# A change to a kernel

A Trainium2 kernel in raw Bass. Each change is traced through the code before it is run; then its result is given, and at the end why.

## The inputs

From the reference program:

~~~python
D_MODEL = 1024
BATCH = 1
SEQ = 256
DEPTH = 2
N_A = DEPTH // 2
N_B = DEPTH - N_A
CONV_W = 3
N_HEADS = 8
HEAD_DIM = D_MODEL // N_HEADS
BLOCK = 256
TOPK = 3
Q_CHUNK = 32
ROT_DIM = HEAD_DIM // 4
ROPE_THETA = 500000.0
MEM_LEN = 256
MEM_HEADS = 4
MEM_HEAD_DIM = D_MODEL // MEM_HEADS
D_FF = ((8 * D_MODEL + 3 * 256 - 1) // (3 * 256)) * 256
EPS = 1e-6
DEPTH_2 = 1
DN_HEADS = 8
DN_HEAD_DIM = 128
DN_WIDTH = DN_HEADS * DN_HEAD_DIM
CONV_K = 5
CHUNK = 64
MLA_HEADS = 8
Q_LORA = 512
KV_LORA = 256
NOPE_DIM = 128
ROPE_DIM = 64
V_DIM = 128
QK_DIM = NOPE_DIM + ROPE_DIM
MLA_WIDTH = MLA_HEADS * V_DIM
ROPE_THETA_2 = 10000.0
Q_BLOCK = 128
N_EXPERTS = 16
CAPACITY_FACTOR = 2
D_EXPERT = 1024
N_BRANCHES = 2
N_MOD = 6
IN_SPLITS = (3 * DN_WIDTH,
             DN_WIDTH,
             2 * DN_HEADS,
             2 * DN_HEADS,
             Q_LORA,
             KV_LORA,
             ROPE_DIM,
             N_BRANCHES * D_MODEL)
N_IN = sum(IN_SPLITS)
def setup_inputs(seed=0):
    out = dict(first_inputs(seed))
    for name, value in second_inputs(seed + 1).items():
        if name != "x":
            out[name + "_2"] = value
    return out
def setup_inputs(seed=0):
    import zlib
    import numpy as np
    out = dict(_drawn_inputs(seed))
    spreads = {}
    factors = {'norm_mem': 8.0,
     'norm_memkv': 8.0,
     'norm_ffn': 3.278,
     'norm_final': 2.714,
     'kv_norm': 8.0,
     'b_mod_2': 4.165,
     'g_mix_2': 5.612,
     'a_log_2': 2.745,
     'dn_o_gain_2': 8.0,
     'q_gain_2': 8.0,
     'w_uq_2': 3.131,
     'kv_gain_2': 8.0,
     'g_ffn_2': 5.005}
    for name, (base, spread) in spreads.items():
        noise = np.random.default_rng([zlib.crc32(name.encode()), seed]).standard_normal(out[name].shape)
        drawn = base * np.exp(spread * noise) if base else spread * noise
        out[name] = __import__('jax').numpy.asarray(drawn.astype(out[name].dtype))
    for name, factor in factors.items():
        out[name] = (out[name] * factor).astype(out[name].dtype)
    return out
~~~

## The kernel

This version passes the check below. Parts that the changes do not touch are left out, as marked.

~~~python
import math
import concourse.bass as bass
import numpy as np
from concourse import mybir
ALU = mybir.AluOpType
ACT = mybir.ActivationFunctionType
F32 = mybir.dt.float32
F32R = mybir.dt.float32r
I32 = mybir.dt.int32
AX_X = mybir.AxisListType.X
P = 128
EPS = 1e-6
RING = 4
# ... lines 14 to 16 left out
BANK = 512
SEQ = 256
D = 1024
KT = D // P
# ... lines 21 to 38 left out
class Queue:
    def __init__(self, sem, chain):
        self.sem, self.n, self.ops = sem, 0, []
        self.chain, self.links = chain, 0
    def do(self, fn, *after):
        self.n += 1
        def run(e):
            for sem, value in after:
                e.wait_ge(sem, value)
            fn(e).then_inc(self.sem, 1)
        self.ops.append(run)
        return (self.sem, self.n)
    def raw(self, fn):
        self.ops.append(fn)
class Chain:
    def __init__(self, e, sem, base):
        self.e, self.sem, self.base, self.k = e, sem, base, 0
    def link(self, ins):
        self.k += 1
        ins.then_inc(self.sem, 1)
        self.e.wait_ge(self.sem, self.base + self.k)
    def link_but_one(self, ins, last=False):
        self.k += 1
        ins.then_inc(self.sem, 1)
        if self.k > 1:
            self.e.wait_ge(self.sem, self.base + self.k - (0 if last else 1))
def build(nc, A, out):
    sbuf_at = {}
    top = [0]
    def place(name, shape, dt, offset=None):
        size = 4 * int(np.prod(shape[1:]))
        if offset is None:
            offset = top[0]
            top[0] += (size + 31) // 32 * 32
        sbuf_at[name] = offset
        return nc.alloc_sbuf_tensor_at(name, list(shape), dt, offset=BASE + offset)
    BASE = (nc.sbuf_base + 63) // 64 * 64
    S = {n: nc.alloc_semaphore(n) for n in (
# ... lines 77 to 79 left out
    raw_in = [nc.alloc_semaphore(f"raw_in{s}") for s in range(RING)]
# ... lines 81 to 86 left out
    G = bank[:4]
    X = bank[4:]
# ... lines 89 to 92 left out
    ident = place("ident", [P, P], F32)
# ... lines 94 to 108 left out
    F0 = top[0]
# ... lines 110 to 123 left out
    def finish(rows_done, rows):
        stored = nc.alloc_semaphore("stored")
# ... lines 126 to 155 left out
        (dst, src), = parts
# ... lines 157 to 161 left out
    def load_chunks(n, source, base, beside=None):
        def run(e):
            def one(c, u):
                slot = (base + u) % RING
                m = base + c
                e.wait_ge(S["chunk_used"], m + 1)
# ... lines 168 to 177 left out
    def hi_split(e, m, slot):
# ... lines 179 to 181 left out
        e.wait_ge(S["chunk_used"], m + 1)
        w = width_of(m)
        e.activation(whi[slot][:, 0:w], raw[slot][:, 0:w], ACT.Copy).then_inc(S["hi_ready"], 1)
    def lo_split(e, m, slot):
        e.wait_ge(S["hi_ready"], m + 1)
        e.wait_ge(S["chunk_used"], m + 1)
# ... lines 188 to 193 left out
    def gemm(n, source, pe_chunk, act_chunk=None, dve_chunk=None, ready=(), act_ready=(),
# ... lines 195 to 208 left out
        def run_pe(e):
            for sem, value in ready:
                if (sem, value) not in tiles_of:
                    e.wait_ge(sem, value)
            def one(c, u):
                slot = (base + u) % RING
                first = isinstance(c, int) and c == 0
# ... lines 216 to 223 left out
                pe_chunk(e, c, (u + b0) % RING, slot).then_inc(S["chunk_used"], 1)
# ... lines 225 to 233 left out
        def runner(split, chunk, waits, sem, evbase, links, chain):
            def run(e):
                def one(c, u):
                    splits(e, c, u, split)
                    if chunk is not None:
                        if isinstance(c, int) and c == 0:
                            for s_, v_ in waits:
                                e.wait_ge(s_, v_)
                        e.wait_ge(S["chunk_used"], RING + base + c + 1)
                        ch = Chain(e, chain[0], chain[1] + c * links)
                        chunk(e, c, (u + b0) % RING, ch).then_inc(sem, 1)
                        assert ch.k == links, (ch.k, links)
                if chunk is not None and n >= 2 * RING:
                    for s_, v_ in waits:
                        e.wait_ge(s_, v_)
# ... lines 249 to 261 left out
    def chunk_in_parts(source, parts, bk=None, act_chunk=None, dve_chunk=None, act_ready=(), dve_ready=(), dve_links=0, by_dve=False, split_at=0, beside=None, apart=False):
# ... lines 263 to 282 left out
        def run_last(e):
            parts[-1](e, bk, slot).then_inc(S["chunk_used"], 1)
        def run_act(e):
            for w in act_ready:
                e.wait_ge(*w)
            e.wait_ge(S["chunk_used"], RING + base + 1)
            act_chunk(e, 0, bk, None).then_inc(S["act_evac"], 1)
        def run_dve(e):
            for w in dve_ready:
                e.wait_ge(*w)
            e.wait_ge(S["chunk_used"], RING + base + 1)
# ... lines 294 to 297 left out
        for i, part in enumerate(parts[1:-1], 1):
# ... lines 299 to 323 left out
    def fm_chunk(bh, bl, width=256, kts=KT):
        fs = width // P
# ... lines 326 to 354 left out
    def fm_part(bh, bl, f, ks=range(KT), width=256):
        def part(e, u, slot):
# ... lines 357 to 363 left out
        return part
    def tm_part(bh, bl, t, ks=range(KT), width=256):
        def part(e, u, slot):
            xs = slice(t * P, (t + 1) * P)
# ... lines 368 to 374 left out
        return part
    def tm_pairs(bh, bl, pairs, width=256):
        def part(e, u, slot):
            for t, k in pairs:
                xs = slice(t * P, (t + 1) * P)
# ... lines 380 to 385 left out
        return part
# ... lines 387 to 389 left out
    def copy_tm(dst, width=256, first=0):
        return lambda e, c, u, ch: e.activation(
            dst[:, :, bass.ds(first + c * width, width)],
            G[u][:, 0:TT * width].rearrange("p (t n) -> p t n", t=TT), ACT.Copy)
    def add_tm(dst, width=256):
# ... lines 395 to 401 left out
    vat, r = {}, 0
    for n_, k_ in VROWS:
        vat[n_] = r
# ... lines 405 to 411 stand in the diff
    mix_in = nc.alloc_semaphore("first_gain_in")
    x_in = nc.alloc_semaphore("x_in")
    pos_in = nc.alloc_semaphore("positions_in")
    ang = place("ang", [P, 4, SEQ], F32, offset=sbuf_at["a_hi"] + 16384)
    pos_f = place("pos_f", [P, 2, SEQ], F32, offset=sbuf_at["a_hi"] + 20480)
    angles = place("angles", [P, 4, SEQ], F32, offset=sbuf_at["a_lo"] + 16384)
    pos_i = place("pos_i", [P, 2, SEQ], I32, offset=sbuf_at["a_lo"] + 20480)
# ... lines 419 to 422 left out
    def load_vectors(e):
        for n_, k_ in VROWS[1:]:
            src = A[n_]
            flat = src.rearrange(" ".join("abc"[:len(src.shape)]) + " -> (" + " ".join("abc"[:len(src.shape)]) + ")")
            e.dma_start(vrow[vat[n_]:vat[n_] + k_, 0, :], flat.rearrange("(k p) -> k p", p=P)).then_inc(misc, 16)
        w5 = A["conv_w_2"][0].rearrange("w (k p) -> (w k) p", p=P)
# ... lines 429 to 435 stand in the diff
    MISC = (misc, 16 * (len(VROWS) + 4))
    t_ones = pool.do(lambda e: e.memset(ones[:, :], 1.0))
    t_nh = pool.do(lambda e: e.memset(neg_half[:, :], -0.5))
    t = pool.do(lambda e: e.memset(eps[:, :], EPS))
    t_eps = pool.do(lambda e: e.memset(eps[:, 0:1], 128 * EPS), t)
    pool.do(lambda e: e.memset(ident[:, :], 0.0))
    t = pool.do(lambda e: e.memset(swap1[:, :], 0.0))
    t_id = pool.do(lambda e: e.affine_select(out=ident[:, :], in_=ident[:, :], compare_op=ALU.not_equal,
# ... lines 444 to 452 left out
    for n_ in range(4):
        dve.raw(lambda e, n_=n_: e.memset(small[:, 164 + n_:165 + n_], 0.0).then_inc(S["chunk_used"], 1))
    act.do(lambda e: e.activation(small[:, 160:161], neg_half[:, 0:1], ACT.Square), t_nh)
    for n_ in range(4):
        dve.raw(lambda e, n_=n_: e.memset(small[:, 179 + n_:180 + n_], 0.0).then_inc(S["act_evac"], 1))
        dve.raw(lambda e, n_=n_: e.memset(small[:, 168 + n_:169 + n_], 0.0).then_inc(S["dve_evac"], 1))
        dve.raw(lambda e, n_=n_: e.memset(small[:, 172 + n_:173 + n_], 0.0).then_inc(S["lo_ready"], 1))
    xfree = {0: None, 1: None, 2: None, 3: None}
# ... lines 461 to 463 left out
    def rstd_rows(src, ready, width, half=None, by_act=False):
# ... lines 465 to 467 left out
        a_ = dve.do(lambda e: e.tensor_tensor_reduce(
# ... lines 469 to 472 left out
        t = dve.do(lambda e: e.tensor_scalar(rs, ss, 1.0 / width, EPS, ALU.mult, ALU.add), a_, b_)
# ... lines 474 to 488 left out
    def turn_rows(src, ready, by_pair=None):
# ... lines 490 to 501 left out
    def split_features(toks, gain, free, into=None, behind=None):
# ... lines 503 to 631 left out
        tp = softmax(0, ts)
# ... lines 633 to 651 left out
        xfree[0] = xfree[1] = t_soft[heads - 1]
# ... lines 653 to 669 left out
    KEEP = F0 + 43072
    MW = D // 4
    cw = place("cw", [P, KT, 64], F32, offset=F0 + 41024)
    csil = place("csil", [P, KT], F32, offset=KEEP + 256)
    mrow = place("mrow", [P, MW], F32, offset=KEEP + 288)
    bcol = place("bcol", [P, 48], F32, offset=KEEP + 1312)
    bpair = place("bpair", [P, 16], F32, offset=KEEP + 1504)
    xgain, xbias = small[:, 140:148], small[:, 148:156]
    mod_used = nc.alloc_semaphore("mod_used")
    side_in = [nc.alloc_semaphore(f"mod_in{s}") for s in range(RING)]
# ... lines 680 to 682 left out
    def mod_load(v_, j):
        n_ = MOD_ORDER.index(v_)
        def load(e):
            if n_:
                e.wait_ge(mod_used, 4 * (n_ - 1) + j + 1)
            e.dma_start(side[j][:, :, :], A["w_mod_2"][0].rearrange("(k p) n -> p k n", p=P)
                        [:, 2 * j:2 * j + 2, v_ * D:(v_ + 1) * D]).then_inc(side_in[j], 16)
        return load
    def modulate(v_, j):
        n_ = MOD_ORDER.index(v_)
# ... lines 693 to 708 left out
                t = dve.do(lambda e: e.tensor_tensor(mrow[:, :], mrow[:, :], G[3][:, 0:MW], ALU.add), done, t_mod["row"])
# ... lines 710 to 712 left out
    mem_in = nc.alloc_semaphore("mem_in")
# ... lines 714 to 716 left out
    for t_ in range(TT):
# ... lines 718 to 721 left out
    def unread_identity(n):
        def run(e):
            e.wait_ge(*t_id)
            for _ in range(n):
                e.matmul(G[2][:, 0:P], ident[:, :], ident[:, :], start=True, stop=True)
        pe.raw(run)
    unread_identity(8)
    t = pe.do(lambda e: e.transpose(G[3][:, 0:16], vrow[0:16, 0, :], ident[0:16, 0:16]), (mix_in, 16), t_id)
# ... lines 730 to 738 left out
    for j in range(2):
        tp_ = pool.do(lambda e, j=j: e.tensor_copy(pos_f[:, j, :], pos_i[:, j, :]), (pos_in, 48))
        t = pool.do(lambda e, j=j: e.tensor_scalar(ang[:, 0, :], pos_f[:, j, :], invf[:, j:j + 1], None, ALU.mult), tp_, t)
        for q, shift in ((0, 0.25), (1, 0.0)):
# ... lines 743 to 745 left out
            for part, (a_, b_) in zip((TP1, TP2, TP3), ((0, 2), (2, 3), (3, 2))):
                t = pool.do(lambda e, p_=part, b_=b_: e.tensor_scalar(ang[:, b_, :], ang[:, 1, :], -p_, None, ALU.mult), t)
                t = pool.do(lambda e, a_=a_, b_=b_: e.tensor_tensor(ang[:, b_, :], ang[:, b_, :], ang[:, a_, :], ALU.add), t)
# ... lines 749 to 752 left out
    def copy_bc(first):
        return lambda e, c, u, ch: e.activation(bc_flat[:, (first + c) * BANK:(first + c + 1) * BANK], G[u][:, :], ACT.Copy)
    gemm(4, cols(W), fm_chunk(h_hi, h_lo), act_chunk=copy_bc(0), ready=[th])
    sp.raw(load_vectors)
    sp.raw(load_mem)
    V0 = X[0]
# ... lines 759 to 772 stand in the diff
    mem_rows = norm_rows(mem, [(mem_in, 16), th], by_act=True)
    gemm(4, cols(W, first=D), fm_chunk(h_hi, h_lo), act_chunk=copy_bc(4))
    t_bc = act_evacs()
    def conv_chunk(e, c, u, ch):
# ... lines 777 to 794 left out
    keys2 = [place("keys2a", [P, 6, SEQ], F32, offset=sbuf_at["a_lo"] + 16 * SEQ * 4),
             place("keys2b", [P, 2, SEQ], F32, offset=sbuf_at["a_hi"] + 16 * SEQ * 4)]
    t_memkv = split_features(turn_rows(xn, mem_rows), lambda k: col("norm_memkv", k), [t_vcol], into=h2)
    ev0 = st.evac_v
    gemm(4, cols(W, first=2 * D), fm_chunk(h_hi, h_lo), dve_chunk=conv_chunk, dve_links=9,
# ... lines 800 to 804 left out
    for j, (tab, n_) in enumerate(((rope1, ROT), (rope2, P))):
# ... lines 806 to 808 left out
    def mem_attention(l, features, into, key, vector):
# ... lines 810 to 812 left out
        if l == 0:
            gemm(2, cols(W, first=D), tm_chunk(*features), act_chunk=copy_tm(vv), act_ready=[x_ready])
        else:
            gemm(1, cols(W, first=D + 512), tm_chunk(*features), act_chunk=copy_tm(vv, first=512), act_ready=[x_ready],
# ... lines 817 to 828 left out
        to = attention(4, 2, 256 ** -0.5, score, vv, (pb0, pb1), ptb, [act_evacs(), dve_evacs()], free=[all_used()],
                       vector=vector)
# ... lines 831 to 871 left out
    down_bank = nc.alloc_semaphore("down_bank")
    down_n = {"n": 0}
    def down(n, source, beside, held):
# ... lines 875 to 878 left out
        def chunk(e, c, u, slot):
# ... lines 880 to 882 left out
            for kb in ([(kk, b) for b in DOWN_BANKS for kk in range(2)] if last else
                       [(kk, b) for kk in range(2) for b in DOWN_BANKS]):
                kk, b = kb
# ... lines 886 to 905 left out
    def gemm_straight(n, source, chunk, beside, held=0):
        base = st.n
        load_chunks(n, source, base, beside)
        def run_pe(e):
            for c in range(n):
                e.wait_ge(S["hi_ready"], base + c + 1)
                e.wait_ge(S["lo_ready"], RING + base + c + 1)
                chunk(e, c, c % RING, (base + c) % RING).then_inc(S["chunk_used"], 1)
# ... lines 914 to 921 left out
    def rope_fm(buf, tiles, tab, swap, rows, ready, tmp, first=0, between=None):
# ... lines 923 to 925 left out
        for j in range(n):
            kk = min(2, tiles - 2 * j)
# ... lines 928 to 987 left out
    to = attention(8, 1, 128 ** -0.5, score1, vv, (pb0, pb1), ptb, [t_q, t1, t_causal],
                   causal=causal, free=[all_used()], vector=0, beside={h: lambda: next(memory_side) for h in range(8)})
    gemm(4, cols(A["moba_w_o"][0]), tm_chunk(a_hi, a_lo), dve_chunk=add_tm(x), ready=[to])
    mem_attention(1, (h_hi, h_lo), h2, lambda k: keys2[k // 6][:, k % 6, :], 4)
    A0 = sbuf_at["a_hi"]
    XN = sbuf_at["xn"]
# ... lines 994 to 1002 left out
    gt_in, gfin_in = nc.alloc_semaphore("gt_in"), nc.alloc_semaphore("gfin_in")
    def load_late(e):
        for w in mem_done:
            e.wait_ge(*w)
        for j, v_ in enumerate((2, 5)):
            e.dma_start(gtb[:, j, :], A["b_mod_2"][:, v_ * D:(v_ + 1) * D].broadcast_to((P, D))).then_inc(gt_in, 16)
        e.dma_start(gfin[:, :], A["norm_final"].rearrange("(a d) -> a d", a=1).broadcast_to((P, D))).then_inc(gfin_in, 16)
        for j, nm in enumerate(("a_log_2", "dt_bias_2")):
            e.dma_start(dtb[:, j, :], A[nm].rearrange("a b c -> a (b c)").broadcast_to((P, 16))).then_inc(gfin_in, 16)
    def modulation_prepare():
        after = [all_used(), dve_evacs()]
        row = t_mod["row"]
        t0 = dve.do(lambda e: e.memset(mexp[:, :], 0.0), *after)
        for c in range(4):
            cs = slice(32 * c, 32 * c + 32)
            t1 = dve.do(lambda e, c=c, cs=cs: e.tensor_copy(mexp[cs, c * MW:(c + 1) * MW], mrow[cs, :]), t0, row)
        t = dve.do(lambda e: e.tensor_reduce(srow[:, :], ident[:, :].rearrange("p (c v) -> p v c", c=4), AX_X, ALU.add), t_id, *after)
        for j, v_ in enumerate((2, 5)):
            t2 = dve.do(lambda e, j=j, v_=v_: e.tensor_scalar(sel[:, j, :], ones[:, :], srow[:, v_:v_ + 1], None, ALU.mult), t)
        return row, t1, t2
    def modulation_rows(prepared):
# ... lines 1024 to 1032 stand in the diff
                mcol[:, j, :].rearrange("p (c h) -> p c h", h=2), src,
                bcol[:, 8 * v_:8 * v_ + 8].rearrange("p (c h) -> p c h", h=2), ALU.add), tp)
            if gain:
# ... lines 1036 to 1046 stand in the diff
            for hf in range(2):
                b = 1 + hf
                hs = slice(hf * BANK, (hf + 1) * BANK)
                tp = pe.do(lambda e, j=j, b=b, hs=hs: e.matmul(X[b][:, :], sel[:, j, :], mexp[:, hs], start=True, stop=True),
# ... lines 1051 to 1058 left out
    def gained(t_, hf, xs, tok):
        hs = slice(hf * BANK, (hf + 1) * BANK)
# ... lines 1061 to 1091 left out
    for hf in range(2):
# ... lines 1093 to 1100 left out
    for t_ in range(TT):
        t_x0 = dve.do(lambda e, t_=t_: e.tensor_scalar(x[:, t_, :], xn[:, t_, :], roots[:, t_:t_ + 1], None, ALU.mult), t_root1, th)
    Win = A["w_in_2"][0]
    S0 = sbuf_at["w_mod0"]
# ... lines 1105 to 1158 left out
    conv_silu = nc.alloc_semaphore("conv_silu")
# ... lines 1160 to 1214 left out
        return chunk_in_parts(cols(Win, first=C_Z + c * 256), [tm_part(h_hi, h_lo, t_, ks_) for t_ in range(TT) for ks_ in np.array_split(range(KT), pieces // 2)],
                              act_chunk=lambda e, c_, u, ch: e.activation(
                                  zs[:, :, c * 256:(c + 1) * 256], G[u][:, :].rearrange("p (t n) -> p t n", t=TT),
                                  ACT.Copy if c < 2 else ACT.Silu),
                              act_ready=[mod_done], bk=bk)
# ... lines 1220 to 1227 left out
        cs = slice(64 * b, 64 * b + 64)
        t_swap2 = half_swap(swap2[cs, cs], ROPE_2, t)
    gemm(3, cols(Win, first=C_CQ), fm_chunk(h_hi, h_lo), act_chunk=lat_evac, ready=[th], act_ready=[th, t_x0])
# ... lines 1231 to 1233 left out
        dst = slot[:, 0:KT * 96].rearrange("p (k n) -> p k n", k=KT)
# ... lines 1235 to 1251 left out
    for t_ in range(TT):
        tp = pe.do(lambda e, t_=t_: e.transpose(X[2][:, t_ * 96:t_ * 96 + 96], krab[:, t_ * P:(t_ + 1) * P], ident[0:96, 0:96]),
                   t_krab, xfree[2])
# ... lines 1255 to 1257 left out
    for j, (k0, k1) in enumerate(((0, 4), (4, 6))):
        tp = sums_done[j]
        t2 = dve.do(lambda e, j=j, n_=(k1 - k0) * P: e.tensor_scalar(rl[:, j, :], X[j][:, 0:SEQ], 1.0 / n_, EPS, ALU.mult, ALU.add), tp, th)
        xfree[j] = t2
        t3 = act.do(lambda e, j=j: e.activation(rl[:, j, :], rl[:, j, :], ACT.Sqrt), t2)
        t3 = dve.do(lambda e, j=j: e.reciprocal(rl[:, j, :], rl[:, j, :]), t3)
        for k in range(k0, k1):
            g_ = col("q_gain_2", k) if j == 0 else col("kv_gain_2", k - 4)
            t4 = dve.do(lambda e, j=j, k=k, g_=g_: e.scalar_tensor_tensor(
# ... lines 1267 to 1271 left out
    for t_ in range(TT):
        tp = pe.do(lambda e, t_=t_: e.transpose(X[3][:, t_ * P:(t_ + 1) * P], krT[:, t_, :, :].rearrange("p a n -> p (a n)"), ident[:, :]),
                   t_krT, xfree[3])
    t_krr = xfree[3] = act.do(lambda e: e.activation(krr[:, :], X[3][:, 0:SEQ], ACT.Copy), tp)
    conv[0].chunk(1)
    def uq_chunk(e, c, u, slot):
        e.wait_ge(*(xfree_at[c] if c < 2 else (S["act_evac"], ea_uq + c - 1)))
        w_hi, w_lo = (w[slot][:, 0:4 * 384].rearrange("p (k n) -> p k n", k=4) for w in (whi, wlo))
        pairs = [(G[u][:, hh * SEQ:(hh + 1) * SEQ], lambda w, k, hh=hh: w[:, k, 2 * P * hh:2 * P * hh + P]) for hh in range(2)]
        pairs.append((X[c % 2][:, 0:SEQ], lambda w, k: w[:, k, P:2 * P]))
        for dst, of in pairs:
# ... lines 1283 to 1292 left out
    rotated_in = [nc.alloc_semaphore(f"rotated_in{c}") for c in range(4)]
# ... lines 1294 to 1297 left out
        dst, v = uq_views(c, slot)
# ... lines 1299 to 1308 left out
    def ukv_chunk(e, c, u, slot):
        e.wait_ge(*(xfree_at[2 + c] if c < 2 else (S["act_evac"], ea_kv)))
        for hh in range(2):
            dst = G[u][:, hh * SEQ:(hh + 1) * SEQ]
            for k in range(2):
                a_ = k * BANK + hh * 256
# ... lines 1315 to 1318 left out
        for t_ in range(TT):
# ... lines 1320 to 1334 left out
        xfree[b] = t_ukv
# ... lines 1336 to 1339 left out
    tp = pe.do(lambda e: e.matmul(X[2][:, 0:SEQ], swap2[:, :], krr[:, :], start=True, stop=True), t_krr, t_swap2, xfree[2])
# ... lines 1341 to 1343 left out
        cs = slice(64 * b, 64 * b + 64)
        dve.do(lambda e, b=b, cs=cs: e.tensor_tensor(krz[b][cs, :], krr[cs, :], krt[cs, :], ALU.add), t, t_l)
# ... lines 1346 to 1360 left out
    for b in range(2):
        cs = slice(64 * b, 64 * b + 64)
        pool.do(lambda e, b=b, cs=cs: e.memset(blk[cs, cs], 1.0), t)
        pool.do(lambda e, b=b, cs=cs: e.memset(hal[cs, b, :], 1.0), t)
        t2 = pool.do(lambda e, b=b, cs=cs: e.memset(tri[cs, :, cs], 1.0), t)
        pool.do(lambda e, cs=cs: e.affine_select(out=id64[cs, :], in_=id64[cs, :], compare_op=ALU.not_equal,
                                                 fill=1.0, base=0, pattern=[[-1, CH]], channel_multiplier=1), t2)
        pool.do(lambda e, cs=cs: e.affine_select(out=tri[cs, 0, cs], in_=tri[cs, 0, cs], compare_op=ALU.is_ge,
                                                 fill=0.0, base=0, pattern=[[1, CH]], channel_multiplier=-1), t2)
        pool.do(lambda e, cs=cs: e.affine_select(out=tri[cs, 1, cs], in_=tri[cs, 1, cs], compare_op=ALU.is_ge,
                                                 fill=0.0, base=0, pattern=[[-1, CH]], channel_multiplier=1), t2)
# ... lines 1372 to 1376 left out
        for d_ in range(2):
            v_ = msk[cs, 0, d_, :].rearrange("p (n s) -> p n s", s=2)
# ... lines 1379 to 1382 left out
        for l in range(6):
            sz = 2 ** (l + 1)
            v_ = lev[cs, l, :].rearrange("p (n s) -> p n s", s=sz)
# ... lines 1386 to 1420 left out
        for t_ in range(TT):
# ... lines 1422 to 1770 left out
    def sig_tm(dst, func, first=0):
# ... lines 1772 to 1806 left out
    to = attention(8, 1, 192 ** -0.5, score2, vm, (pb0, pb1), ptb, [t_ukv, t_rope2, t_kz], free=[all_used()],
                   beside={"first": z_second, **{h: lambda h=h: beside_head(h) for h in range(1, 8)}},
                   behind={h: lambda h=h: behind_head(h) for h in (2, 4, 6, 7)})
# ... lines 1810 to 1812 left out
        gemm(1, cols(Win, first=col0 + c * 256), tm_chunk(h_hi, h_lo), act_chunk=sig_tm(dst, func, c * 256), act_ready=list(free))
# ... lines 1814 to 1884 left out
        for n_ in range(3):
# ... lines 1886 to 1904 left out
    def ga_part(c):
        pairs = [(t_, k) for t_ in range(TT) for k in range(KT)]
        return chunk_in_parts(cols(Win, first=C_G + c * 256), [tm_pairs(h_hi, h_lo, pairs[a_:b_]) for a_, b_ in ((0, 5), (5, 10), (10, 16))],
                              split_at=1 if c < 3 else None, act_chunk=lambda e, c_, u, ch: sig_tm(ga, ACT.Sigmoid, c * 256)(e, 0, u, ch), act_ready=group[0].done)
# ... lines 1909 to 1929 left out
    class OutNorm:
# ... lines 1931 to 1969 left out
        def features(self, j, bk, *free):
# ... lines 1971 to 1977 left out
            at = 8 * (1 - self.grp) + 2 * j
# ... lines 1979 to 2003 left out
        xfree[b] = xl[b][0]
# ... lines 2005 to 2010 left out
    def dn_part(e, dst, slot, ks, ts=range(TT)):
# ... lines 2012 to 2033 left out
    def unread_heads(n):
        b, waits = (dn_bank + 2) % RING, list(bank_free[(dn_bank + 2) % RING])
# ... lines 2036 to 2042 left out
        xfree[j] = onorm[1].features(j, X[j], xfree[j])
# ... lines 2044 to 2055 left out
        for kk in range(2):
# ... lines 2057 to 2063 left out
    def merged_features(c, t_in):
        tp = turn_columns(merged, c, X[c], t_in, xfree[c])
        x3 = X[c][:, :].rearrange("p (k t) -> p k t", k=2)
        dsl = slice(2 * c, 2 * c + 2)
        th = act.do(lambda e: e.activation(h_hi[:, dsl, :], x3, ACT.Copy), tp)
        tl = dve.do(lambda e: e.tensor_tensor(h_lo[:, dsl, :], x3, h_hi[:, dsl, :].bitcast(F32), ALU.subtract), th)
        xfree[c] = tl
# ... lines 2071 to 2074 left out
    rw_in = nc.alloc_semaphore("router_in")
    cE, m8, sm, iot = small[:, 64:80], small[0:N_EXP, 80:88], small[:, 88:96].rearrange("p (a t) -> p a t", a=4), small[:, 96:128]
    by_k = lambda v_: mcol[:, v_, :].rearrange("p (k a) -> p k a", a=1).broadcast_to((P, KT, N_EXP))
    zr = place("zr", [N_EXP, SEQ], F32, offset=sbuf_at["rope2"])
# ... lines 2079 to 2087 left out
        tp = pe.do(lambda e: e.matmul(X[3][:, 0:N_EXP], ones[:, :], aff[:, 0, 0, :], start=True, stop=True), t_b, xfree[3])
        xfree[3] = dve.do(lambda e: e.tensor_copy(cE, X[3][:, 0:N_EXP]), tp)
# ... lines 2090 to 2093 left out
    for c in range(1, 4):
        half = chunk_in_parts(cols(A["w_o_dn_2"][0], first=c * 256),
                              [lambda e, u, slot, c=c, t=t: dn_chunk(c, (t,))(e, 0, u, slot) for t in range(TT)],
                              dve_chunk=merge(c), dve_links=1, by_dve=True, split_at=0 if c < 3 else None)
        next(half)
# ... lines 2099 to 2102 left out
            t_cE = router_constant()
        for _ in half:
            pass
        t_merge[c] = dve_evacs()
# ... lines 2107 to 2119 stand in the diff
                yield "w_gate_2", x_, j
            for j in range(4):
                yield "w_up_2", x_, j
            if x_:
                for j in range(4):
# ... lines 2125 to 2134 stand in the diff
        e.dma_start(rw[:, :, :], A["w_router_2"][0].rearrange("(k p) n -> p k n", p=P)).then_inc(rw_in, 16)
        for n_ in range(3):
            load_expert(e, n_)
    sp.raw(early_experts)
    def next_experts(c):
        def run(e):
            if c == 2:
                e.wait_ge(*t_gated)
            for n_ in ((3, 4), (5,), (6,))[c]:
                load_expert(e, n_)
# ... lines 2145 to 2148 left out
    mk_ = place("mk_", [E, SEQ], F32, offset=sbuf_at["rope2"] + 1024)
    act.do(lambda e: e.activation(small[:, 177:178], neg_half[:, 0:1], ACT.Exp))
    def residual(c):
        def chunk(e, c_, u, ch):
            if c:
                e.wait_ge(S["dve_evac"], ev_r + c)
            cs = slice(c * 256, (c + 1) * 256)
# ... lines 2156 to 2162 left out
    def row_squares(c, t_in):
        for t_ in range(TT):
            cs = slice(c * 256, (c + 1) * 256)
# ... lines 2166 to 2174 left out
        tp = turn_columns(x, c, X[b], t_in, xfree[b])
# ... lines 2176 to 2192 left out
        for hf in range(2):
# ... lines 2194 to 2197 left out
        for t_ in range(TT):
# ... lines 2199 to 2203 left out
    def out_part(ks):
        def part(e, u, slot):
# ... lines 2206 to 2244 left out
    Sa = place("Sa", [P, TT, E * C], F32R, offset=sbuf_at["rope1"])
# ... lines 2246 to 2249 left out
    hx = [place(f"hx{j}", [P, KT * C], F32, offset=sbuf_at["h_lo"] + 6144 + 1024 * j) for j in range(2)]
    hT = [place(f"hT{j}", [P, 2, P], F32, offset=F0 + 41024 + 1024 * j) for j in range(2)]
# ... lines 2252 to 2264 left out
    for t_ in range(TT):
# ... lines 2266 to 2277 left out
    for t_ in range(TT):
        tp = pe.do(lambda e, t_=t_: e.transpose(X[1][0:E, t_ * P:(t_ + 1) * P], a0[:, t_, :], ident[:, :]), t_aff, xfree[1])
# ... lines 2280 to 2282 left out
    xfree[1] = t
    for r_ in range(C // 8):
        a_, b_ = r_ % 2, (r_ + 1) % 2
        t = dve.do(lambda e, a_=a_: e.max(m8, cur[:, a_, :]), t)
        t = dve.do(lambda e, a_=a_, b_=b_: e.match_replace(cur[:, b_, :], m8, cur[:, a_, :], -1.0), t)
    ps = cur[:, 1, :]
    t_mk = dve.do(lambda e: e.tensor_scalar(mk_[:, :], cur[:, 0, :], 0.0, None, ALU.is_lt), t)
    for t_ in range(TT):
        tp = pe.do(lambda e, t_=t_: e.transpose(X[1][:, t_ * E:(t_ + 1) * E], mk_[:, t_ * P:(t_ + 1) * P], ident[0:E, 0:E]),
# ... lines 2292 to 2294 left out
    for t_ in range(TT):
        tp = pe.do(lambda e, t_=t_: e.transpose(X[0][:, t_ * E:(t_ + 1) * E], ps[:, t_ * P:(t_ + 1) * P], ident[0:E, 0:E]), t, xfree[0])
# ... lines 2297 to 2299 left out
    H = E // 2
    half = lambda buf, t_, hf: buf[:, t_, hf * H * C:(hf + 1) * H * C].rearrange("p (e c) -> p e c", e=H)
    by_half = lambda v_, t_, hf: v_[:, t_, hf * H:(hf + 1) * H].rearrange("p (e a) -> p e a", a=1).broadcast_to((P, H, C))
    t_S = {}
    for hf in range(2):
        for t_ in range(TT):
            t_S[hf, t_] = dve.do(lambda e, t_=t_, hf=hf: e.tensor_tensor(
                half(Sa, t_, hf), iot.rearrange("p (a c) -> p a c", a=1).broadcast_to((P, H, C)),
                by_half(a1, t_, hf), ALU.is_equal), t, t_i)
    e_used, e_silu, e_hid, e_turned, e_hT, e_yev, e_gates, e_out = (nc.alloc_semaphore(n_) for n_ in (
        "expert_chunk_used", "expert_silu", "expert_hidden", "expert_turned", "expert_hidden_T",
        "expert_y_dve", "gates_turned", "expert_group_out"))
# ... lines 2312 to 2324 stand in the diff
    def first_gate(j, gathered):
        def run(e):
            e.wait_ge(*gathered)
            expert_chunk(e, "w_gate_2", 0, j, XG[0][:, 0:W4], lambda k: xeT[:, k, 0:C])
        pe.raw(run)
    for n_, (hf, k) in enumerate((hf, k) for hf in range(2) for k in range(KT)):
        b = 1 + n_ % 3
# ... lines 2332 to 2338 stand in the diff
        xfree[b] = xe_at[k]
        if n_ in (2, 4, 6, 8):
            first_gate(n_ // 2 - 1, xe_at[min(n_ - 1, KT - 1)])
    e4 = lambda buf, t_: buf[:, t_, :].rearrange("p (e c) -> p e c", e=E)
    for t_ in range(TT):
        t_SG = dve.do(lambda e, t_=t_: e.tensor_tensor(
# ... lines 2345 to 2369 stand in the diff
            if x_ >= 2:
                e.wait_ge(e_hid, x_ - 1)
            for name, o_ in (("w_gate_2", 0), ("w_up_2", W4)):
                for j in range(4):
                    if x_ == 0 and o_ == 0:
                        continue
                    expert_chunk(e, name, x_, j, XG[x_ % 2][:, o_:o_ + W4], lambda k: xeT[:, k, x_ * C:(x_ + 1) * C])
                    if x_ == E - 1:
                        unread(e, XG[E % 2], 4, Sa[:, 0, 0:384])
        def down(x_):
            e.wait_ge(e_hT, x_ + 1)
            if x_ == E - 1:
                into = XG[E % 2]
            elif x_:
                e.wait_ge(e_yev, x_)
                into = XD
            else:
# ... lines 2387 to 2393 stand in the diff
                    unread(e, XT, (2, 4, 2, 6)[j], Sa[:, 0, 0:384])
        def turn_hidden(x_):
            e.wait_ge(e_hid, x_ + 1)
            if x_:
                e.wait_ge(e_hT, x_)
# ... lines 2399 to 2405 stand in the diff
            e.wait_ge(*xe_at[KT - 1])
            for g_ in range(E // 4):
                for t_ in range(TT):
                    o_ = (g_ % 2) * SEQ + t_ * P
                    ins = e.transpose((XD, XT)[g_ // 2][:, o_:o_ + P], SG[:, t_, g_ * P:(g_ + 1) * P], ident[:, :])
# ... lines 2411 to 2417 left out
        for x_ in range(E):
# ... lines 2419 to 2424 left out
            if x_ == E - 1:
                unread(e, XG[E % 2], 4, Sa[:, 0, 0:384])
# ... lines 2427 to 2433 left out
    g2_in = nc.alloc_semaphore("g_final_in")
    def act_experts(e):
        for w in done_before:
            e.wait_ge(*w)
        def silu(x_):
# ... lines 2439 to 2441 left out
            e.activation(sg[x_ % 2][:, :], XG[x_ % 2][:, 0:W4], ACT.Silu).then_inc(e_silu, 1)
        def hidden_T(x_):
            e.wait_ge(e_turned, x_ + 1)
            if x_ >= 2:
                e.wait_ge(*used("w_down_2", x_ - 2, 3))
            e.activation(hT[x_ % 2][:, :, :], XT[:, 0:W4].rearrange("p (c q) -> p c q", c=2), ACT.Copy).then_inc(e_hT, 1)
# ... lines 2448 to 2458 left out
    def dve_experts(e):
        for w in done_before:
            e.wait_ge(*w)
        def hidden(x_):
# ... lines 2463 to 2465 left out
            e.tensor_tensor(hx[x_ % 2][:, :], sg[x_ % 2][:, :], XG[x_ % 2][:, W4:2 * W4], ALU.mult).then_inc(e_hid, 1)
        def y(x_):
            e.wait_ge(*used("w_down_2", x_, 3))
# ... lines 2469 to 2525 left out
~~~

## The check

Each version is built for the chip and then run in the instruction-level simulator with its race detector on. The run must end, and the outputs must be finite and agree with the reference within bounds. A version can fail by a data race, a semaphore race, a deadlock, NaN or inf, wrong values, a read of memory that it has not written, or a refusal by the build. The simulator fills memory that was never written with NaN and refuses most reads of bytes that still belong to an earlier tile. The race detector takes semaphore waits and drains, with what follows from them, as order. Queue order serves between TensorE's matmuls and transposes, except in the row-tile case below; on another engine it does not order a compute instruction's write after an earlier compute instruction's read, whatever the distance. It also counts as data races, when nothing orders them, two engines on one PSUM bank and 32-partition quadrant, reads included; two matmuls from different row tiles of one tiling mode into one bank and quadrant; and two Pool instructions in which different Q7 cores both read or both write the same 16 partitions, the cores being counted from each operand's start partition. A wait on an engine's compute instruction covers its earlier compute instructions. Most reads of SBUF or PSUM bytes last written under another tensor's name are refused, padding included.

## Change 1, to the kernel above

~~~diff
--- before.py
+++ after.py
@@ -405,7 +405,7 @@
         r += k_
     V1 = r
     vrow = place("vrow", [P, 3, P], F32, offset=F0 + 32832)
-    vpair = place("vpair", [12, 256], F32, offset=F0 + 34368)
+    vpair = place("vpair", [6, 512], F32, offset=F0 + 34368)
     def col(name, k=0):
         return vcol[:, vat[name] + k:vat[name] + k + 1]
     misc = nc.alloc_semaphore("vectors_in")
@@ -429,7 +429,7 @@
         e.dma_start(vrow[0:CONV2 * 24, 1, :], w5).then_inc(misc, 16)
         e.dma_start(vrow[0:48, 2, :], A["b_mod_2"].rearrange("a (k p) -> (a k) p", p=P)).then_inc(misc, 16)
         for j, v_ in enumerate((A["b_mod_2"][:, 3 * D:4 * D], A["b_mod_2"][:, 4 * D:5 * D], A["g_ffn_2"])):
-            e.dma_start(vpair[4 * j:4 * j + 4, :], v_.rearrange("a (c n) -> (a c) n", c=4)).then_inc(misc, 16)
+            e.dma_start(vpair[2 * j:2 * j + 2, :], v_.rearrange("a (c n) -> (a c) n", c=2)).then_inc(misc, 16)
         e.dma_start(invf[:, :], A["inv_freq"]).then_inc(pos_in, 16)
         for j, nm in enumerate(("positions", "positions_2")):
             e.dma_start(pos_i[:, j, :], A[nm].broadcast_to((P, SEQ))).then_inc(pos_in, 16)
@@ -759,14 +759,14 @@
     pe.do(lambda e: e.transpose(V0[:, 0:V1], vrow[0:V1, 0, :], ident[0:V1, 0:V1]), MISC, (mix_in, 16), t_id, xfree[0])
     pe.do(lambda e: e.transpose(V0[:, 128:128 + 120], vrow[0:120, 1, :], ident[0:120, 0:120]))
     pe.do(lambda e: e.transpose(V0[:, 248:296], vrow[0:48, 2, :], ident[0:48, 0:48]))
-    pairs = vpair[:, :].rearrange("r (p h) -> r h p", h=2)
-    for h in range(2):
-        t = pe.do(lambda e, h=h: e.transpose(V0[:, 296 + 12 * h:308 + 12 * h], pairs[:, h, :], ident[0:12, 0:12]))
+    fours = vpair[:, :].rearrange("r (p h) -> r h p", h=4)
+    for h in range(4):
+        t = pe.do(lambda e, h=h: e.transpose(V0[:, 296 + 6 * h:302 + 6 * h], fours[:, h, :], ident[0:6, 0:6]))
     dve.do(lambda e: e.tensor_copy(vcol[:, 16:V1], V0[:, 16:V1]), t)
     dve.do(lambda e: e.tensor_copy(bcol[:, :], V0[:, 248:296]))
-    by_pair = V0[:, 296:320].rearrange("p (h j c) -> p j c h", h=2, j=3)
+    by_four = V0[:, 296:320].rearrange("p (h j c) -> p j c h", h=4, j=3)
     for j, dst in enumerate((bpair[:, 0:8], bpair[:, 8:16], xgain)):
-        dve.do(lambda e, j=j, dst=dst: e.tensor_copy(dst.rearrange("p (c h) -> p c h", h=2), by_pair[:, j, :, :]))
+        dve.do(lambda e, j=j, dst=dst: e.tensor_copy(dst.rearrange("p (c h) -> p c h", h=4), by_four[:, j, :, :]))
     t_vcol = xfree[0] = dve.do(lambda e: e.tensor_copy(vcol[:, 128:248], V0[:, 128:248]))
     t = act.do(lambda e: e.activation(csil[:, :], vcol[:, vat["c_2"]:vat["c_2"] + KT], ACT.Silu), t_vcol)
     t_cw = dve.do(lambda e: e.tensor_copy(cw[:, :, 32:33], csil[:, :].rearrange("p (k a) -> p k a", a=1)), t, t_cw0)
@@ -1024,9 +1024,11 @@
         row, t1, t2 = prepared
         for h in range(2):
             tp = pe.do(lambda e, h=h: e.transpose(X[0][:, h * P:(h + 1) * P], mrow[:, h * P:(h + 1) * P], ident[:, :]), row, xfree[0])
-        for h in range(2):
-            tp = pe.do(lambda e, h=h: e.transpose(X[0][:, (2 + h) * P:(3 + h) * P], mrow[:, :].rearrange("p (q h) -> p h q", h=2)[:, h, :],
-                                                  ident[:, :]))
+        for h in range(4):
+            for a_ in range(2):
+                t4 = pe.do(lambda e, h=h, a_=a_: e.matmul(X[3][64 * a_:64 * a_ + 64, h * P:(h + 1) * P],
+                                                          mrow[:, :].rearrange("p (q h) -> p h q", h=4)[:, h, :], ident[:, :],
+                                                          start=True, stop=True), xfree[3])
         for j, (v_, gain) in enumerate(((0, None), (1, "g_mix_2"), (3, None), (4, "g_ffn_2"))):
             src = X[0][:, 0:2 * P].rearrange("p (h c v) -> p c h v", h=2, c=4)[:, :, :, v_]
             t = dve.do(lambda e, j=j, v_=v_, src=src: e.tensor_tensor(
@@ -1036,11 +1038,15 @@
                 t = dve.do(lambda e, j=j, gain=gain: e.scalar_tensor_tensor(
                     out=mcol[:, j, :], in0=mcol[:, j, :], scalar=1.0, in1=vcol[:, vat[gain]:vat[gain] + KT],
                     op0=ALU.add, op1=ALU.mult), t)
-        pv = X[0][:, 2 * P:4 * P].rearrange("p (h c v) -> p v c h", h=2, c=4)
-        ch2 = lambda v_: v_.rearrange("p (c h) -> p c h", h=2)
-        t = dve.do(lambda e: e.tensor_tensor(ch2(xbias), pv[:, 4, :, :], ch2(bpair[:, 8:16]), ALU.add), tp, t)
-        t = dve.do(lambda e: e.scalar_tensor_tensor(out=xgain, in0=xbias, scalar=1.0, in1=xgain, op0=ALU.add, op1=ALU.mult), t)
-        t = dve.do(lambda e: e.tensor_tensor(ch2(xbias), pv[:, 3, :, :], ch2(bpair[:, 0:8]), ALU.add), t)
+        for a_ in range(2):
+            fs = slice(64 * a_, 64 * a_ + 64)
+            pv = X[3][fs, :].rearrange("p (h c a v) -> p a v c h", h=4, c=2, a=2)[:, a_, :, :, :]
+            ch4 = lambda v_, fs=fs: v_[fs, :].rearrange("p (c h) -> p c h", h=4)
+            t = dve.do(lambda e, pv=pv, ch4=ch4: e.tensor_tensor(ch4(xbias), pv[:, 4, :, :], ch4(bpair[:, 8:16]), ALU.add), t4, t)
+            t = dve.do(lambda e, fs=fs: e.scalar_tensor_tensor(out=xgain[fs, :], in0=xbias[fs, :], scalar=1.0, in1=xgain[fs, :],
+                                                               op0=ALU.add, op1=ALU.mult), t)
+            t = dve.do(lambda e, pv=pv, ch4=ch4: e.tensor_tensor(ch4(xbias), pv[:, 3, :, :], ch4(bpair[:, 0:8]), ALU.add), t)
+        xfree[3] = t
         xfree[0] = t
         tcol = t
         for j in range(2):
@@ -2107,13 +2113,21 @@
     t_merged = t_merge[3]
     first_split(st.n + 1)
     E, C = N_EXP, CAP
-    NSLOT = 22
+    NSLOT, NCH = 22, 12 * E
     first = st.n + 4
     ring_at = [sbuf_at[f"{n_}{(first + i) % RING}"] for i in range(RING) for n_ in ("w_raw", "w_hi")]
-    wexp = [place(f"w_exp{i}", [P, 2, D], F32, offset=at)
-            for i, at in enumerate((F0 + 24576, F0 + 32768, A0 + 16384, A0 + 24576, A0 + 32768, S0, S0 + 24576,
-                                    S0 + 8192, S0 + 16384, A0, A0 + 8192, *ring_at, A0 + 40960, XN, sbuf_at["x"]))]
+    NP = NSLOT // 2
+    free_in_order = (F0 + 24576, F0 + 32768, A0 + 16384, A0 + 24576, A0 + 32768, S0, S0 + 24576,
+                     S0 + 8192, S0 + 16384, A0, A0 + 8192, *ring_at, A0 + 40960, XN, sbuf_at["x"])
+    pair_of = [next((i, j) for i in range(NSLOT) for j in range(NSLOT)
+                    if free_in_order[i] == a_ and free_in_order[j] == a_ + 8192)
+               for a_ in (F0 + 24576, A0 + 16384, S0, S0 + 16384, A0, *(min(free_in_order[i], free_in_order[i + 2]) for i in (11, 12, 15, 16)), A0 + 32768)] + [(20, 21)]
+    chunk_of = {i: 2 * m + hf for m, two in enumerate(pair_of) for hf, i in enumerate(two)}
+    wpair = [place(f"w_exp_pair{m}", [P, 4, D], F32, offset=free_in_order[two[0]]) for m, two in enumerate(pair_of[:-1])]
+    wexp = [wpair[m][:, 2 * hf:2 * hf + 2, :] for m in range(NP - 1) for hf in range(2)]
+    wexp += [place(f"w_exp{i}", [P, 2, D], F32, offset=free_in_order[i]) for i in pair_of[-1]]
     e_in = [nc.alloc_semaphore(f"expert_in{s_}") for s_ in range(NSLOT)]
+    pair_in = [nc.alloc_semaphore(f"expert_pair_in{m}") for m in range(NP)]
     def order():
         for x_ in range(E):
             for j in range(4):
@@ -2125,10 +2139,29 @@
                     yield "w_down_2", x_ - 1, j
         for j in range(4):
             yield "w_down_2", E - 1, j
-    def load_expert(e, n_):
-        name, x_, j = list(order())[n_]
-        e.dma_start(wexp[n_ % NSLOT][:, :, :],
-                    A[name][0][x_][256 * j:256 * j + 256, :].rearrange("(p k) n -> p k n", k=2)).then_inc(e_in[n_ % NSLOT], 16)
+    def pair_rows(m):
+        name, x_, j = list(order())[2 * m]
+        return A[name][0][x_][256 * j:256 * j + 512, :].rearrange("(p k) n -> p k n", k=4)
+    def load_half(e, n_, sem):
+        e.dma_start(wexp[n_ % NSLOT][:, :, :], pair_rows(n_ // 2)[:, n_ % 2 * 2:n_ % 2 * 2 + 2, :]).then_inc(sem, 16)
+    def load_expert(e, i):
+        load_half(e, chunk_of[i], e_in[chunk_of[i]])
+    def load_pair(e, m):
+        if m == NCH // 2 - 1:
+            for hf in range(2):
+                load_half(e, 2 * m + hf, e_in[hf])
+        elif m % NP == NP - 1:
+            for hf in range(2):
+                load_half(e, 2 * m + hf, pair_in[m % NP])
+        else:
+            e.dma_start(wpair[m % NP][:, :, :], pair_rows(m)).then_inc(pair_in[m % NP], 16)
+    def landed(n_):
+        m = n_ // 2
+        if n_ < NSLOT:
+            return e_in[n_], 16
+        if m == NCH // 2 - 1:
+            return e_in[n_ % 2], 32
+        return pair_in[m % NP], (32 if m % NP == NP - 1 else 16) * (m // NP)
     def early_experts(e):
         for w in t_o:
             e.wait_ge(*w)
@@ -2312,13 +2345,15 @@
     XG, XD, XT = X[0:2], X[2], X[3]
     chunk_at = {key: n_ for n_, key in enumerate(order())}
     W4 = D // 4
+    def group_of(name, row, c):
+        return row[:, c * W4:(c + 1) * W4] if name == "w_down_2" else row.rearrange("p (q c) -> p c q", c=4)[:, c, :]
     def expert_chunk(e, name, x_, j, dst, lhs):
         n_ = chunk_at[name, x_, j]
-        e.wait_ge(e_in[n_ % NSLOT], 16 * (n_ // NSLOT + 1))
+        e.wait_ge(*landed(n_))
         for kk in range(2):
             for c in range(4):
                 ins = e.matmul(dst[32 * c:32 * c + 32, :], lhs(2 * j + kk),
-                               wexp[n_ % NSLOT][:, kk, c * W4:(c + 1) * W4],
+                               group_of(name, wexp[n_ % NSLOT][:, kk, :], c),
                                start=(j == 0 and kk == 0), stop=(j == 3 and kk == 1))
         ins.then_inc(e_used, 1)
     xe_at = {}
@@ -2332,7 +2367,7 @@
         cs = slice(hf * H * C, (hf + 1) * H * C)
         for i, (t_, part) in enumerate((t_, part) for t_ in range(TT) for part in (x_hi, x_lo)):
             tp = pe.do(lambda e, b=b, k=k, t_=t_, part=part, i=i, cs=cs: e.matmul(
-                X[b][:, 0:H * C], part[:, t_, (k // 2) * 256:(k // 2 + 1) * 256].rearrange("p (q h) -> p h q", h=2)[:, k % 2, :], Sa[:, t_, cs],
+                X[b][:, 0:H * C], part[:, t_, (k // 4) * 512:(k // 4 + 1) * 512].rearrange("p (q h) -> p h q", h=4)[:, k % 4, :], Sa[:, t_, cs],
                 start=(i == 0), stop=(i == 3)), t_S[hf, t_], t_rows[t_], xfree[b])
         xe_at[k] = act.do(lambda e, b=b, k=k, cs=cs: e.activation(xeT[:, k, cs], X[b][:, 0:H * C], ACT.Identity,
                                                                   bias=xbias[:, k:k + 1], scale=xgain[:, k:k + 1]), tp, *cap_free)
@@ -2345,25 +2380,25 @@
             e4(SG, t_), e4(Sa, t_).bitcast(F32), a0[:, t_, :].rearrange("p (e a) -> p e a", a=1).broadcast_to((P, E, C)), ALU.mult), tp)
     done_before = [(S["pe_done"], pe.n), (S["act_done"], act.n), (S["dve_done"], dve.n), act_evacs(), dve_evacs()]
     act.do(lambda e: e.activation(small[:, 178:179], neg_half[:, 0:1], ACT.Silu))
-    NCH = 12 * E
     def used(name, x_, j):
         return (e_used, chunk_at[name, x_, j] + 1)
     def sp_experts(e):
-        for n_ in range(7, NCH):
-            if n_ == 7:
+        for i in range(7, NSLOT):
+            if i == 7:
                 e.wait_ge(*t_merged)
-            elif 11 <= n_ < 19:
-                e.wait_ge(S["chunk_used"], RING + first - 4 + (n_ - 11) // 2 + 1)
-            elif n_ == 19:
+            elif 11 <= i < 19:
+                e.wait_ge(S["chunk_used"], RING + first - 4 + (i - 11) // 2 + 1)
+            elif i == 19:
                 e.wait_ge(*t_x1)
-            elif n_ == 20:
+            elif i == 20:
                 e.wait_ge(*t_rows[1])
-            elif n_ == 21:
+            elif i == 21:
                 e.wait_ge(*t_held)
                 e.wait_ge(*x_read[1])
-            elif n_ >= NSLOT:
-                e.wait_ge(e_used, n_ - NSLOT + 1)
-            load_expert(e, n_)
+            load_expert(e, i)
+        for m in range(NP, NCH // 2):
+            e.wait_ge(e_used, 2 * (m - NP) + 2)
+            load_pair(e, m)
     sp.raw(sp_experts)
     def pe_experts(e):
         def gate_up(x_):
@@ -2387,7 +2422,7 @@
                 e.wait_ge(e_gates, 2)
                 into = XD
             for j in range(4):
-                expert_chunk(e, "w_down_2", x_, j, into[:, 0:W4], lambda k: hT[x_ % 2][:, k % 2, (k // 2) * C:(k // 2 + 1) * C])
+                expert_chunk(e, "w_down_2", x_, j, into[:, 0:W4], lambda k: hT[x_ % 2][:, k // 4, (k % 4) * C:(k % 4 + 1) * C])
                 if x_ == E - 2:
                     unread(e, XG[E % 2], 4, Sa[:, 0, 0:384])
                 elif x_ == E - 1:
@@ -2399,7 +2434,7 @@
             else:
                 e.wait_ge(e_gates, 2)
             for c in range(2):
-                ins = e.transpose(XT[:, c * P:(c + 1) * P], hx[x_ % 2][:, :].rearrange("p (q h) -> p h q", h=2)[:, c, :], ident[:, :])
+                ins = e.transpose(XT[:, c * P:(c + 1) * P], hx[x_ % 2][:, c * P:(c + 1) * P], ident[:, :])
             ins.then_inc(e_turned, 1)
         def turn_gates():
             e.wait_ge(*t_SG)
~~~

### Trace

1. The hunks, in order.
- `vpair` grows from [12,256] to [6,512] at F0+34368.
- Its three DMAs write two rows each, on `misc`.
- Four transposes into `V0[:, 296:320]`; `bpair` and `xgain` take (c h) with h=4.
- Eight new matmuls of `mrow` into `X[3]`, waiting on `xfree[3]`.
- `xbias` and `xgain` are formed per partition half; `xfree[3]` is set.
- Slots become `wpair`; `chunk_of` and 11 `pair_in` semaphores are new.
- `pair_rows`, `load_half`, `load_pair`, `landed`.
- `group_of` strides the gate and up columns by 4.
- The gather uses stride 4 in blocks of 512.
- `sp_experts` has two loops.
- The `hT` index and the hidden transpose change.

2. Space of `vpair`. It spanned 34368 to 35392 and now ends at 36416. The next printed tenant is `cw` at F0+41024. Tenants placed in left-out lines cannot be checked. There are still three DMAs, so `MISC` keeps its count.

3. Feature order of the vectors. Row 2j+c, element n holds feature 512c+n, with n=4p+h. Transpose h writes columns 296+6h+(2j+c): 296..301 for h=0 and 314..319 for h=3. The split `(h j c)` is 4·3·2=24 columns. Destination column k=4c+h on partition p holds feature 512(k//4)+4p+k%4. The gather reads `(k // 4) * 512` plus 4q+`k % 4`, the same feature: k=5 gives 512+4p+1 on both sides.

4. The `mrow` matmuls. By `mexp[cs, c * MW:(c + 1) * MW]`, row 32c'+v, column n is feature 256c'+n of vector v. The stationary operand is [128,64] (columns 4q+h), so `X[3][64a+q, 128h+col] = mrow[col, 4q+h]`. Partition 64a+q needs feature 512c+4(64a+q)+h = 256(2c+a)+4q+h, which is row 32(2c+a)+v. The view `(h c a v)` is 4·2·2·32=512 columns, and `[:, a_]` picks that row. The indices agree.

5. Can the matmul spread a NaN that a transpose would have passed by? It contracts all 128 rows of `mrow` against `ident`. All four blocks of 32 rows are already copied into `mexp` and contracted by `e.matmul(X[b][:, :], sel[:, j, :], mexp[:, hs]`, whose result is finite, so every row of `mrow` is finite.

6. PSUM rules for those matmuls. Each has `start=True, stop=True`. The Trainium skill, "PSUM — Partial Sum Buffer", states that this flag clears bits and leaves data alone, so earlier h blocks survive. Outputs start at partitions 0 and 64, legal column tiles, and all eight share one row tile. `mrow` is covered by the `row` wait of the two transposes earlier on the TensorE stream.

7. Order around `X[3]`. The writes wait on `xfree[3]`. The first DVE reader waits on `t4`, the eighth matmul, which covers the other seven. Each DVE instruction waits on the previous `t`, so the second write of `xbias[fs]` follows its read by `scalar_tensor_tensor`. All operands of one instruction start at 64·a_, with at most one PSUM input. The readers of `X[0]` wait on `tp`, now the last writer of that bank. Whether `xfree[3]` names the last user of the bank at this call depends on left-out lines.

8. The pairing. Indices of `free_in_order` give (0,1), (2,3), (5,7), (8,6), (9,10), four ring pairs from (11,13), (12,14), (15,17), (16,18), then (4,19) since A0+32768+8192 = A0+40960, and (20,21): 11 pairs, equal to NP. The ring pairs require neighbouring `w_raw` and `w_hi` slots 8192 bytes apart and an even `first`; the placement and `st.n` are left out. `wpair[0]` ends at F0+40960, below `hT` at F0+41024.

9. First round. `chunk_of` maps 0..3 to themselves, 5→4, 7→5, 8→6, 6→7, 9→8, 10→9, the ring to 10..17, 4→18, 19..21 to themselves. `load_expert(e, i)` writes the bytes of `free_in_order[i]` behind the same wait as before, since both callers and `sp_experts` count by place. Each chunk gets 16 on its own `e_in`, and `landed` asks for 16. `first_gate` needs chunks 0..3, loaded as i=0..3. No wait for i=7..21 names `e_used`, so the new order adds no cycle. The bytes are written and read under the same `w_exp_pair` name.

10. Later rounds, NCH=192, m=11..95.
- m=11 waits `e_used` ≥ 2 (chunks 0 and 1), fills `wpair[0]`, `pair_in[0]`=16; chunks 22 and 23 wait 16·1.
- m=21 waits 22, issues two halves on `pair_in[10]`; chunks 42 and 43 wait 32·1, the full sum of both DMAs.
- m=32 waits 44, after the waits at 32 have passed; chunks 64 and 65 wait 64.
- m=94 waits 168; 94%11=6 and 94//11=8, so 128 after eight loads (m=17, 28, …, 94).
- m=95 waits 170 (chunks 168 and 169, slots 14 and 15), writes `wexp[14]` and `wexp[15]` on `e_in[0]` and `e_in[1]`, which go from 16 to 32; `landed` asks for 32.
Every increment follows the previous wait on its semaphore through `e_used`. A load waits only on chunks 22 places back, so TensorE can always advance. The Trainium skill, "Trainium Kernel Development and Optimization", gives the 256 on the core, of which some are reserved; the total with 11 more cannot be formed from the printed lines.

11. Weight rows. `order()` yields groups of four, so chunk 2m has j=0 or 2. `pair_rows` puts row 256j+4p+k on partition p. Chunk j=1, kk=0 holds k=2, row 4p+2, and meets `lhs(2)`. Chunk j=3, kk=1 holds row 512+4p+3 and meets `lhs(7)`. Both equal the feature of step 3.

12. Hidden layout. Gate and up group c takes columns 4q+c, so `hx[32c+tok, q]` is hidden feature 4q+c. Transposing columns 128c₂+p gives `hT[p, c₂, 32c+tok]` = feature 512c₂+4p+c. The down index `[:, k // 4, (k % 4) * C:…]` therefore holds 512(k//4)+4p+k%4, the row that step 11 assigns. Down keeps contiguous output columns, so its consumers see the old layout. The stride of 4 is an element step in a later dimension; the Trainium skill, "SBUF — State Buffer", states that later dimensions step along the partition, and the last element 4·255+3=1023 stays within the row.

13. End of the ring. Places 20 and 21 (`XN`, `x`) keep chunks 174 and 175 as last users. Place 17 now ends with chunk 190 or 191, and place 4 with 172. Any reuse of these bytes after the experts lies in left-out lines.

14. Weighing. The printed lines show no certain fault: layouts agree in steps 3, 4, 11 and 12, and the semaphore values agree in steps 9 and 10. Several points stay open on unprinted code, among them the extra kilobyte of `vpair`, the ring adjacency, and the history of `X[3]`. The riskiest new access is the reload of a whole pair, closed by `e.wait_ge(e_used, 2 * (m - NP) + 2)`; next is the write to `X[3]`, guarded by `xfree[3]`. The version is expected to pass.

Verdict before the run: it passes the check (chance of passing: 66 in 100).

### Result

The version passed the check. It also gave the right result on a Trainium2 chip.

## Why change 1 passed

A near version read memory that it had not written, or went out of bounds:

~~~text
RuntimeError: Attempt to read data for sbuf tensor w_exp0_184 (id: 141) accessed memory that's potentially conflicting with
  - w_pair0_206 (line 74, 
~~~

From that version to this one:

~~~diff
--- before.py
+++ after.py
@@ -2124,6 +2124,7 @@
                for a_ in (F0 + 24576, A0 + 16384, S0, S0 + 16384, A0, *(min(free_in_order[i], free_in_order[i + 2]) for i in (11, 12, 15, 16)), A0 + 32768)] + [(20, 21)]
     chunk_of = {i: 2 * m + hf for m, two in enumerate(pair_of) for hf, i in enumerate(two)}
-    wexp = {n_: place(f"w_exp{n_}", [P, 2, D], F32, offset=free_in_order[i]) for i, n_ in chunk_of.items()}
-    wpair = [place(f"w_pair{m}", [P, 4, D], F32, offset=free_in_order[two[0]]) for m, two in enumerate(pair_of[:-1])]
+    wpair = [place(f"w_exp_pair{m}", [P, 4, D], F32, offset=free_in_order[two[0]]) for m, two in enumerate(pair_of[:-1])]
+    wexp = [wpair[m][:, 2 * hf:2 * hf + 2, :] for m in range(NP - 1) for hf in range(2)]
+    wexp += [place(f"w_exp{i}", [P, 2, D], F32, offset=free_in_order[i]) for i in pair_of[-1]]
     e_in = [nc.alloc_semaphore(f"expert_in{s_}") for s_ in range(NSLOT)]
     pair_in = [nc.alloc_semaphore(f"expert_pair_in{m}") for m in range(NP)]
~~~

The most exposed place is the reload of a whole pair. From m=11 on, except where m % 11 is 10 and at m=95, `load_pair` writes two slots with one DMA into `wpair[m % NP]`, while `expert_chunk` reads each half as `wexp[n_ % NSLOT]`. The deciding rule is the check's own, and the message shows it: most reads of bytes last written under another tensor's name are refused.

The line `wexp = [wpair[m][:, 2 * hf:2 * hf + 2, :] for m in range(NP - 1) for hf in range(2)]` makes slots 0 to 19 views of the pair tensors, so half loads, pair loads and matmuls use one name. Slots 20 and 21 stay separate tensors and are only loaded through `load_half`.

The near version placed `w_exp{n_}` and `w_pair{m}` as two tensors over the same bytes. Load m=11 wrote `w_pair0`, and slot 22 % 22 = 0 was then read as `w_exp0`. The message names that pair, `w_exp0_184` against `w_pair0_206`; the reader is likely chunk 22's matmul. The printed waits and addresses are the same in both versions, so the refusal concerns the name and likely not the data; that version on a chip is not run.

Timing is closed by `e.wait_ge(e_used, 2 * (m - NP) + 2)`, which holds the reload until both old chunks are used, and by `landed`, which waits for the full DMA count.

The trace in hindsight. Steps 9 and 10 decided it: step 9 noted the shared `w_exp_pair` name, for the first round only, and step 10's counts hold (m=94: pair 6, eight loads, 128). Step 9's sentence on the name is too broad: slots 20 and 21 are written and read as `w_exp20` and `w_exp21`, not under a `w_exp_pair` name, which does no harm since each has one name throughout. Steps 2, 7, 8 and 13 rested on left-out lines, as did the semaphore total in step 10. Step 5 assumed that the passing kernel's `mexp` product, read in left-out lines, is finite. The pass settles, for this build and run, the extra 1024 bytes of `vpair`, the ring adjacency, the history of `X[3]` and the semaphore total.

To carry over. When several SBUF slots are merged so that one DMA fills them together, check that the half loads, the merged load and the readers all go through one tensor and its views, in the reload rounds as well as the first. Check also that the merged load waits for the last use of every slot it covers.
